# A change to a kernel

A Trainium2 kernel in raw Bass. Each change is traced through the code before it is run; then its result is given, and at the end why.

## The inputs

From the reference program:

~~~python
D_MODEL = 1024
BATCH = 1
SEQ = 256
DEPTH = 2
DEC_BATCH = 8
DEC_SEQ = 4
PAST_LEN = 256
PAGE_SIZE = 128
HEAD_DIM = 64
H_A = 8
H_B = 8
MIX_W_EVEN = (H_A + H_B) * HEAD_DIM
DIL_PATTERNS = ((128, 1), (512, 4), (2048, 16))
WINDOW_MAX = 2048
DIL_Q_BLOCK = 64
SB_Q_BLOCK = 128
SB_BIAS_INIT = -6.0
H_C = 4
DK_C = 128
DV_C = 128
H_D = 16
P_D = 64
N_D = 64
G_D = 4
D_INNER_D = H_D * P_D
CONV_W = 4
CONV_DIM = D_INNER_D + 2 * G_D * N_D
MIX_W_ODD = H_C * DV_C + D_INNER_D
IN_W_ODD = 2 * H_C * DK_C + 2 * H_C * DV_C + D_INNER_D + CONV_DIM + H_D
CHUNK = 64
D_FF = 2816
N_EXPERTS = 8
TOP_K = 2
D_FF_E = 3584
N_EVEN = (DEPTH + 1) // 2
N_ODD = DEPTH // 2
EPS = 1e-6
kernel_name = 'hybrid_dilated_stickbreak_hgrn2_mamba2_step'
~~~

The reference program's inputs, by name, type and shape:

~~~text
x_prompt: float32 [1, 256, 1024]
x_sample: float32 [8, 4, 1024]
cache_win_k: float32 [8, 1, 256, 8, 64]
cache_win_v: float32 [8, 1, 256, 8, 64]
cache_sb_k: float32 [20, 1, 128, 8, 64]
cache_sb_v: float32 [20, 1, 128, 8, 64]
page_table: int32 [8, 2]
state_hgrn: float32 [8, 1, 4, 128, 128]
state_ssm: float32 [8, 1, 16, 64, 64]
state_conv: float32 [8, 1, 3, 1536]
norm_mix_even: float32 [1, 1024]
w_in_even: float32 [1, 1024, 3072]
w_out_even: float32 [1, 1024, 1024]
sb_bias: float32 [1, 8]
norm_ffn_even: float32 [1, 1024]
w1_ffn: float32 [1, 1024, 2816]
w3_ffn: float32 [1, 1024, 2816]
w2_ffn: float32 [1, 2816, 1024]
norm_mix_odd: float32 [1, 1024]
w_in_odd: float32 [1, 1024, 4624]
hgrn_lb_logits: float32 [2, 512]
hgrn_gain: float32 [1, 512]
conv_w: float32 [1, 4, 1536]
conv_b: float32 [1, 1536]
dt_bias: float32 [1, 16]
a_log: float32 [1, 16]
d_skip: float32 [1, 16]
ssm_gain: float32 [1, 1024]
w_out_odd: float32 [1, 1536, 1024]
norm_ffn_odd: float32 [1, 1024]
w_router: float32 [1, 1024, 8]
we1: float32 [1, 8, 1024, 3584]
we3: float32 [1, 8, 1024, 3584]
we2: float32 [1, 8, 3584, 1024]
norm_final: float32 [1024]
~~~

## The kernel

This version passes the check below. Parts that the changes do not touch are left out, as marked.

~~~python
from contextlib import ExitStack
import concourse.bass as bass
import numpy as np
from concourse import mybir
F32 = mybir.dt.float32
F32R = mybir.dt.float32r
I32 = mybir.dt.int32
ALU = mybir.AluOpType
ACT = mybir.ActivationFunctionType
AX = mybir.AxisListType.X
P = 128
D = 1024
DC = D // P
TP = 256
NB, NT = 8, 4
# ... lines 16 to 51 left out
CC = 12
# ... lines 53 to 92 left out
    core = {k: np.asarray(v, np.float32) for k, v in c.items()}
# ... lines 94 to 106 left out
    al, on = [], []
# ... lines 108 to 127 left out
    at, out = 0, {}
# ... lines 129 to 132 left out
class Count:
    def __init__(self, sem):
        self.sem, self.total, self.base = sem, 0, 0
    def up(self, by=1):
        self.total += by
        return self.sem, by
    def at(self, n):
        assert self.base + n > 0
        return self.sem, self.base + n
    def all(self):
        return self.sem, self.total
class Kernel:
    def __init__(self, nc, ctx, ins, outs, core, attn):
        self.nc, self.ins, self.outs = nc, ins, outs
# ... lines 147 to 150 left out
        self.ps = ctx.enter_context(nc.psum_tensor("ps", [P, 8, 512], F32))
        self.residual = self.sb(ctx, "residual", [P, DC, T])
        self.act = self.sb(ctx, "act", [P, DC, T])
        self.core = self.sb(ctx, "core", [P, self.core_n])
# ... lines 155 to 158 left out
    def sb(self, ctx, name, shape, dt=F32):
        return ctx.enter_context(self.nc.sbuf_tensor(name, shape, dt))
# ... lines 161 to 332 left out
        at = slice(2 * n, 2 * n + 2)
# ... lines 334 to 486 left out
class RouterHead:
# ... lines 488 to 498 left out
        at = k.core_at["ssd_past"][0]
# ... lines 500 to 575 left out
    def choose(self, dve):
        k, lg, gt, eq, chosen = self.k, self.lg, self.gt, self.eq, self.chosen
        def then(ins):
            ins.then_inc(*self.step.up())
            dve.wait_ge(*self.step.all())
        dve.wait_ge(*self.step.all())
# ... lines 582 to 594 left out
def gemm_rows(k, tag, first, total, x, source=None, norm=None, head=None):
# ... lines 596 to 600 left out
    with ExitStack() as s:
# ... lines 602 to 607 left out
        with k.stage() as block:
# ... lines 609 to 629 left out
            def _(act):
                for h in range(len(halves)):
                    if source and h >= source.made:
                        act.wait_ge(*k.count("stored").all())
# ... lines 634 to 664 left out
def copy(eng, out, in_):
    return eng.copy(out, in_) if eng.engine == mybir.EngineType.Activation else eng.tensor_copy(out, in_)
def stage_load_qkv(k, qkv, keys, bias, bias8, pages):
# ... lines 668 to 672 left out
    with ExitStack() as s:
# ... lines 674 to 683 left out
        with k.stage() as block:
            sp_.start()
            @block.sync
            def _(sp):
# ... lines 688 to 695 left out
                k.landed[0], k.issued = k.count("block_loaded0").all(), 1
# ... lines 697 to 806 left out
def store_tokens(k, sp, src, outs, stored):
    for n, out in enumerate(outs):
        col = 512 * (n // 2)
        if n % 2 == 0:
            sp.dma_start(k.outs[out][0, 0].rearrange("(i p) h d -> p i (h d)", p=P), src[:, 0:2, col:col + 512]).then_inc(*stored.up(16))
        else:
            sp.dma_start(k.outs[out].rearrange("b a t h d -> (b a t) (h d)"), src[0:TS, 2, col:col + 512]).then_inc(*stored.up(16))
def stage_attention(k, qkv, v_tokens, k_tokens, keys, bias, bias8, pages):
# ... lines 815 to 818 left out
    with ExitStack() as s:
# ... lines 820 to 837 left out
        scored, taken, z_ready, exped, shifted, weighed, turned, copied, mixed, out = (k.count(n) for n in (
            "scored", "scores_taken", "z_ready", "exped", "shifted", "weighed", "turned", "copied", "mixed", "mixed_out"))
# ... lines 840 to 846 left out
        act_step, dve_step, v_stored = k.count("act_step"), k.count("dve_step"), k.count("stored")
# ... lines 848 to 850 left out
        with k.stage() as block:
            @block.sync
            def _(sp):
# ... lines 854 to 880 left out
                sp.wait_ge(*pages_in.all())
# ... lines 882 to 891 left out
            def _(pe):
# ... lines 893 to 993 left out
                pe.wait_ge(*k.count("tables_in").all())
                pe.wait_ge(*bias_in.all())
# ... lines 996 to 1026 left out
            def _(dve):
                def then(ins, sig=dve_step):
                    ins.then_inc(*sig.up())
                    dve.wait_ge(*sig.all())
# ... lines 1031 to 1131 left out
                dve.wait_ge(*k.count("tables_in").all())
# ... lines 1133 to 1173 left out
            def _(act):
                def then(ins, sig=act_step):
                    ins.then_inc(*sig.up())
                    act.wait_ge(*sig.all())
# ... lines 1178 to 1288 left out
def stage_ffn_up(k, x, hidden_hi, hidden_lo):
# ... lines 1290 to 1294 left out
    with ExitStack() as s:
# ... lines 1296 to 1299 left out
        with k.stage() as block:
# ... lines 1301 to 1305 left out
            def _(pe):
# ... lines 1307 to 1310 left out
                for m in range(2, FC):
# ... lines 1312 to 1315 left out
                    outs = [k.ps[:, 2 * (m % 4) + w, 0:T] for w in range(2)]
                    for w in range(2):
                        for c in range(DC):
                            pe.matmul(outs[w], hi[:, c, w, :], x[0][:, c, :], start=c == 0, stop=False)
                            pe.matmul(outs[w], hi[:, c, w, :], x[1][:, c, :], start=False, stop=False)
                    pe.wait_ge(*sp_.lo_done.at(m + 1))
                    for w in range(2):
                        for c in range(DC):
                            mm = pe.matmul(outs[w], lo[:, c, w, :], x[0][:, c, :], start=False, stop=c == DC - 1)
# ... lines 1325 to 1356 left out
IN_ODD_GROUPS = [(p,) if IN_ODD_ORDER[p] == DT else (p, p + 1)
                 for p in [*range(0, CC, 2), CC, *range(CC + 1, DT, 2)]]
def stage_in_odd(k, x, proj, conv_in, conv_in_s, dt, xc, hg, dta, par):
# ... lines 1360 to 1378 left out
    w = lambda j, c: k.vec[:, 60 + CC * j + c:61 + CC * j + c]
    bias = lambda c: k.vec[:, 108 + c:109 + c]
    outp = lambda c: xc[:, c, 0:TP]
    outs = xc[:, :, TP:T].rearrange("p c (b t) -> p c b t", t=NT)
    w_all = lambda j: k.vec[:, 60 + CC * j:60 + CC * j + CC].unsqueeze(2).unsqueeze(3).broadcast_to([P, CC, NB, NT])
    bias_all = k.vec[:, 108:108 + CC].unsqueeze(2).unsqueeze(3).broadcast_to([P, CC, NB, NT])
    tap_s = dta["tree"][:, 0:CC * TS].rearrange("p (c b t) -> p c b t", c=CC, t=NT)
    with ExitStack() as s:
# ... lines 1387 to 1390 left out
        with k.stage() as block:
# ... lines 1392 to 1414 left out
            def _(pe):
                sp_.start_products(pe, norm, x, [[sp_.tile(k.ps[:, 2 * h + j, 0:T], h, j) for j in range(2)] for h in range(2)], [[done] * 2] * 2)
                pe.wait_ge(*past_in.at(16))
                for c in range(CC):
# ... lines 1419 to 1447 left out
            def _(act):
                def then(ins):
                    ins.then_inc(*act_step.up())
                    act.wait_ge(*act_step.all())
# ... lines 1452 to 1501 left out
            def _(dve):
                def then(ins, sig=dve_step):
                    ins.then_inc(*sig.up())
                    dve.wait_ge(*sig.all())
# ... lines 1506 to 1516 left out
                def extra(g):
# ... lines 1518 to 1532 left out
                    if g == 6:
                        await_chunks(dve, range(X, DT))
                        dve.wait_ge(*placed.at(CC))
                        dve.wait_ge(*past.at(1))
                        dve.wait_ge(*past_turned.at(1))
                        then(dve.tensor_tensor(outs, conv_in_s[:, :, :, 0:NT], w_all(0), ALU.mult))
                        then(dve.tensor_tensor(outs, outs, bias_all, ALU.add))
                        for j in range(1, 4):
                            then(dve.tensor_tensor(tap_s, conv_in_s[:, :, :, j:j + NT], w_all(j), ALU.mult))
                            then(dve.tensor_tensor(outs, outs, tap_s, ALU.add), samples_tapped if j == 3 else dve_step)
# ... lines 1543 to 1556 left out
                        dve.wait_ge(*sigmoids.at(2))
                        then(dve.tensor_tensor(f, f, wide(rest), ALU.mult))
                        dve.tensor_tensor(f, f, wide(low), ALU.add).then_inc(*dve_step.up())
                        dve.tensor_tensor(keep, keep, wide(rest), ALU.mult).then_inc(*dve_step.up())
                    if g == 14:
                        await_chunks(dve, range(Q, Q + 4))
                        dve.wait_ge(*dve_step.all())
                        dve.tensor_tensor(hg["q"], proj[:, Q:Q + 4, :], f, ALU.mult).then_inc(*dve_step.up())
                        for h in (1, 2, 4, 8, 16, 32, 64):
                            pairs = decay[h][:, :, 0:(T if h <= 2 else TP) // h].rearrange("p c (b u) -> p c b u", u=2)
                            then(dve.tensor_tensor(decay[2 * h], pairs[:, :, :, 0], pairs[:, :, :, 1], ALU.mult))
                    if g == 15:
                        dve.tensor_copy(last[:, :, 0:3], conv_in[:, :, TP:TP + 3]).then_inc(*dve_step.up())
                        dve.tensor_copy(last[:, :, 3:27].rearrange("p c (b r) -> p c b r", r=3), conv_in_s[:, :, :, NT:NT + 3])\
                           .then_inc(*dve_step.up())
                norm.apply(dve)
                sp_.take_lo(dve, 0)
                sp_.take_lo(dve, 1)
                dve.wait_ge(*past_turned.at(1))
                dve.tensor_copy(conv_in_s[:, :, :, 0:3],
                                k.ps[:, 7, 0:24 * CC].rearrange("p (c b r) -> p c b r", c=CC, r=3)).then_inc(*past.up())
                half = 0
                for g, group in enumerate(IN_ODD_GROUPS):
                    if len(group) == 2:
                        if half:
                            sp_.take_lo(dve, half + 1)
                        half += 1
                    for p in group:
                        if p in on_dve:
                            dve.wait_ge(*done.at(p + 1))
                            leave(dve, p).then_inc(*out[1].up())
                    extra(g)
def stage_hgrn(k, proj, hg, mixed_out, dt, dta, par):
    q, v, gate = proj[:, Q:Q + 4, :], proj[:, V:V + 4, :], proj[:, G:G + 4, :]
    k0, q0, decay = hg["k"], hg["q"], dta["decay"]
    dtt, at_s, last = dta["tok"], dta["tok_s"], dta["last"]
    last_rows = mixed_out[:, 4:12, :].rearrange("p c t -> p (c t)")[0:27, 0:CC * P]
    last_turned, last_copied, last_stored, dt_turned, dt_copied = (k.count(x) for x in (
        "past_turned", "past_placed", "kv_stored", "d_turned", "d_copied"))
    written, small_in = k.count("vals_in").all(), k.count("keys_in2")
    dve_step = k.count("dve_step")
    with ExitStack() as s:
        kl = k.sb(s, "level_k", [P, 4, T])
        ql = k.sb(s, "level_q", [P, 4, T])
        att = k.sb(s, "att", [P, 9, P])
        attx = k.sb(s, "attx", [P, 4, P])
        vt = k.sb(s, "hgrn_v_tokens", [P, 2, 4 * P])
        vs = k.sb(s, "hgrn_v_samples", [P, P])
        kdt = k.sb(s, "kd_tokens", [P, 2, 4 * P])
        kds = k.sb(s, "kd_samples", [P, P])
        q_own = k.sb(s, "q_by_sample", [P, 4, T])
# ... lines 1608 to 1614 stand in the diff
                 "inter_taken", "state_dot", "state_new", "y_dot", "sq", "sum", "root", "out", "stored", "statep")
        n_ = {x: k.count(x) for x in names}
        attx_in = k.count("odd_tokens_copied")
        def halves(x, H, heads):
            x = x[:, heads, :]
            n = x.shape[1]
            if H <= 2:
                b = x.rearrange("p c (b u) -> p (c b) u", u=2 * H)
                return b[:, :, 0:H], b[:, :, H:2 * H]
            b = x[:, :, 0:TP].rearrange("p c (b u) -> p c b u", u=2 * H)
            return b[:, :, :, 0:H], b[:, :, :, H:2 * H]
        def decays(H, heads):
            x = decay[H][:, heads, :]
            n = x.shape[1]
            if H <= 2:
                b = x.rearrange("p c (b u) -> p (c b) u", u=2)
                return [b[:, :, i:i + 1].broadcast_to([P, n * T // (2 * H), H]) for i in range(2)]
            b = x[:, :, 0:TP // H].rearrange("p c (b u) -> p c b u", u=2)
            return [b[:, :, :, i:i + 1].broadcast_to([P, n, TP // (2 * H), H]) for i in range(2)]
        ALL, PAIRS = slice(0, 4), (slice(0, 2), slice(2, 4))
        tiles_of = lambda bank: k.ps[:, bank:bank + 3, :].rearrange("p i (c n) -> p (i c) n", n=P)
        prompt_of = lambda x: x.rearrange("p c t -> p (c t)")[:, 0:4 * TP]
        sample_of = lambda x: x.rearrange("p c t -> p (c t)")[:, 4 * TP:4 * T]
        by_head = lambda x: x.rearrange("p (c t) -> p c t", c=4)
        bank_of = lambda l: 3 * (l % 2)
        updated = lambda l, pair: n_["level_x"].at(2 if l == 1 else 2 + 4 * (l - 2) + 2 * pair + 2)
        dotted = lambda l, pair: n_["level_dot"].at(2 * l + pair + 1)
        SIDE = (6, 7)
        with k.stage() as block:
            @block.sync
            def _(sp):
                sp.dma_start(state[:, :, :, :].rearrange("p b c v -> p (b c) v"),
                               k.ins["state_hgrn"].rearrange("b a c k v -> k (b a c) v")).then_inc(*n_["state_in"].up(16))
                sp.wait_ge(*written)
                load_rows(k, sp, dta, 0)
                load_rows(k, sp, dta, 1)
                heads = dta["rows_s_dram"].ap().rearrange("(J q u) t -> q J u t", J=2, q=4)
                for q4 in range(4):
                    sp.dma_start(dta["rows_s"][TS * q4:TS * q4 + TS, :, :, :], heads[q4].unsqueeze(0).broadcast_to([TS, 2, 2, TS])).then_inc(*small_in.up(16))
                heads = dta["rows_s_dram"].ap().rearrange("(j u) t -> u j t", u=2)
                for u in range(2):
                    sp.dma_start(dta["ebc"][64 * u:64 * u + 64, :, :], heads[u].unsqueeze(0).broadcast_to([64, 8, TS])).then_inc(*small_in.up(16))
                dta["rows_s_in"] = small_in.all()
# ... lines 1658 to 1671 stand in the diff
                    ins.then_inc(*sig.up())
                    dve.wait_ge(*sig.all())
                def first_update():
                    (a1, _), (_, b2) = halves(k0, 1, ALL), halves(q0, 1, ALL)
                    (k1, _), (_, q2) = halves(kl, 1, ALL), halves(ql, 1, ALL)
                    d1, d2 = decays(1, ALL)
                    dve.tensor_tensor(k1, a1, d2, ALU.mult).then_inc(*n_["level_x"].up())
                    dve.tensor_tensor(q2, b2, d1, ALU.mult).then_inc(*n_["level_x"].up())
                def update(l):
                    H = 1 << (l - 1)
                    for pair, heads in enumerate(PAIRS):
                        dve.wait_ge(*dotted(l - 1, 1 if H <= 2 else pair))
                        k1, q2 = halves(kl, H, heads)[0], halves(ql, H, heads)[1]
                        d1, d2 = decays(H, heads)
                        dve.tensor_tensor(k1, k1, d2, ALU.mult).then_inc(*n_["level_x"].up())
                        dve.tensor_tensor(q2, q2, d1, ALU.mult).then_inc(*n_["level_x"].up())
                def gather(l):
                    dve.wait_ge(*dotted(l, 1))
                    m0, _ = k.core_at["level"]
                    mask = k.core[:, m0 + P * l:m0 + P * l + P].bitcast(I32)
                    n = 9 if l <= 1 else 8
                    then(dve.copy_predicated(att[:, 0:n, :], mask.unsqueeze(1).broadcast_to([P, n, P]), tiles_of(bank_of(l))[:, 0:n, :]),
                         n_["level_in"])
                def new_state(i):
                    hf, c = i // 4, i % 4
                    dve.wait_ge(*n_["state_dot"].at(i + 1))
                    for b in range(4 * hf, 4 * hf + 4):
                        last = TP // 4 + b
                        ins = dve.scalar_tensor_tensor(state[:, b, c, :], state[:, b, c, :], decay[4][:, c, last:last + 1],
                                                       k.ps[:, SIDE[i % 2], P * (b % 4):P * (b % 4) + P], ALU.mult, ALU.add)
                    ins.then_inc(*n_["state_new"].up())
                first_update()
                dve.wait_ge(*n_["halves_kept"].at(2))
                dve.wait_ge(*n_["diag_dot"].at(1))
                then(dve.tensor_tensor(att[:, :, :], tiles_of(5)[:, 0:9, :],
                                       k.const("ident").unsqueeze(1).broadcast_to([P, 9, P]), ALU.mult), n_["level_in"])
                gather(0)
                for l in range(2, 8):
                    update(l)
                    if l < 5:
                        gather(l - 1)
                    if l >= 5:
                        new_state(2 * (l - 5))
                        new_state(2 * (l - 5) + 1)
                k1, d2 = halves(kl, P, ALL)[0], decays(P, ALL)[1]
                dve.wait_ge(*dotted(7, 1))
                dve.tensor_tensor(k1, k1, d2, ALU.mult).then_inc(*n_["kd_done"].up())
                new_state(6)
                new_state(7)
                rp, rss = by_head(prompt_of(rs)), by_head(sample_of(rs))
                out = mixed_out[:, 0:4, :]
# ... lines 1723 to 1735 left out
            def _(act):
# ... lines 1737 to 1739 left out
                    src = tiles_of(bank_of(l))
                    for a in range(0, P, 2 * H):
                        ins = act.copy(att[a:a + H, 0:8, a + H:a + 2 * H], src[a:a + H, 0:8, a + H:a + 2 * H])
                    ins.then_inc(*n_["blocks_in"].up())
                def take_last(n):
                    act.wait_ge(*last_turned.at(n + 1))
                    act.copy(last_rows[:, 512 * n:512 * n + 512], k.ps[0:27, (2, 5, 2)[n], :]).then_inc(*last_copied.up())
                act.preload_act_table_set(LOG_EXP)
                act.copy(halves(kl, 1, ALL)[1], halves(k0, 1, ALL)[1]).then_inc(*n_["halves_kept"].up())
                act.copy(halves(ql, 1, ALL)[0], halves(q0, 1, ALL)[0]).then_inc(*n_["halves_kept"].up())
                for n, dst in enumerate((vt[:, 0, :], vt[:, 1, :], vs[:, :])):
                    act.wait_ge(*n_["tokens_turned"].at(n + 1))
                    act.copy(dst, k.ps[:, (6, 7, 6)[n], 0:dst.shape[1]]).then_inc(*n_["tokens_copied"].up())
                act.wait_ge(*updated(2, 1))
                act.wait_ge(*n_["zeroed"].at(1))
                own = q_own[:, :, :].rearrange("p c (b u) -> p c b u", u=TS + NT)[:, :, :, 0:NT]
                act.copy(own, ql[:, :, TP:T].rearrange("p c (b t) -> p c b t", t=NT)).then_inc(*n_["qe_done"].up())
                act.wait_ge(*n_["kd_turned"].at(1))
                act.copy(kds[:, :], k.ps[:, 6, 0:P]).then_inc(*n_["kd_copied"].up())
                act.wait_ge(*n_["tokens_copied"].at(3))
                for b in range(NB):
                    ins = act.mul(vbd[:, b, :], vs[:, :], k.const("batch_of")[:, b:b + 1])
                ins.then_inc(*n_["by_sample"].up())
                act.wait_ge(*n_["inter_dot"].at(1))
                act.copy(from_state[:, :], k.ps[:, 7, 0:P]).then_inc(*n_["inter_taken"].up())
                act.wait_ge(*n_["level_in"].at(5))
                take_blocks(4)
                take_blocks(5)
                act.wait_ge(*dt_turned.at(1))
                act.copy(dtt[:, :, :], k.ps[:, 5, 0:96].rearrange("p (i n) -> p i n", i=2)).then_inc(*dt_copied.up())
                for w in range(4):
                    r = slice(TS * w, TS * w + TS)
                    act.copy(at_s[r, :, :, :], k.ps[r, 5, 96:144].rearrange("p (m J q u) -> p q m J u", m=3, J=2, q=4)[:, w]).then_inc(*dt_copied.up())
                take_last(0)
                take_last(1)
                take_blocks(6)
                take_last(2)
                act.wait_ge(*dotted(7, 1))
                act.copy(attx[:, :, :], k.ps[:, 3, :].rearrange("p (c n) -> p c n", c=4)).then_inc(*attx_in.up())
                act.wait_ge(*n_["kd_turned"].at(2))
                act.copy(kdt[:, 1, :], k.ps[:, 5, :]).then_inc(*n_["kd_copied"].up())
                for n, dst in enumerate((prompt_of(sq)[:, 0:512], prompt_of(sq)[:, 512:1024], sample_of(sq))):
                    act.wait_ge(*n_["y_dot"].at(n + 1))
                    act.activation(dst, k.ps[:, n, 0:dst.shape[1]], ACT.Square, scale=P ** -0.5).then_inc(*n_["sq"].up())
                act.wait_ge(*n_["kd_turned"].at(3))
                act.copy(kdt[:, 0, :], k.ps[:, 4, :]).then_inc(*n_["kd_copied"].up())
                for n, dst in enumerate((prompt_of(rs)[:, 0:512], prompt_of(rs)[:, 512:1024], sample_of(rs))):
                    act.wait_ge(*n_["sum"].at(n + 1))
                    act.activation(dst, k.ps[:, 3 + (0, 2, 1)[n], 0:dst.shape[1]], ACT.Ln, bias=EPS).then_inc(*n_["root"].up())
# ... lines 1789 to 1795 stand in the diff
                tile = lambda x, c, i: x[:, c, P * i:P * i + P]
                def samples_dot(bank, x1, x2):
                    for c in range(4):
                        mm = pe.matmul(k.ps[TS * c:TS * c + TS, bank, 0:P], x1[:, c, TP:T], x2[:, :, TP:T], start=True, stop=True,
                                       skip_group_check=True)
                    return mm
                def turn_samples(bank, x):
                    for c in range(4):
                        mm = pe.matmul(k.ps[TS * c:TS * c + TS, bank, 0:P], x[:, c, TP:T], ident, start=True, stop=True, skip_group_check=True)
                    return mm
                def turn_tokens(bank, x, i):
                    for c in range(4):
                        mm = pe.transpose(k.ps[:, bank, P * c:P * c + P], tile(x, c, i), ident)
                    return mm
                def dot(l):
                    H, bank = 1 << l, bank_of(l)
                    x1, x2 = (kl, ql) if l else (k0, q0)
                    if l == 1:
                        pe.wait_ge(*n_["halves_kept"].at(2))
                        pe.wait_ge(*n_["level_in"].at(1))
                    if 2 <= l < 6:
                        pe.wait_ge(*n_["level_in"].at(l))
                    if l >= 6:
                        pe.wait_ge(*n_["blocks_in"].at(l - 5))
                    for pair, heads in enumerate(PAIRS):
                        if l:
                            pe.wait_ge(*updated(l, pair))
                        for c in range(heads.start, heads.stop):
                            if H == P:
                                mm = pe.matmul(k.ps[:, bank, P * c:P * c + P], tile(x1, c, 0), tile(x2, c, 1), start=True, stop=True)
                                continue
                            for i in range(2):
                                mm = pe.matmul(k.ps[:, bank + i, P * c:P * c + P], tile(x1, c, i), tile(x2, c, i), start=True, stop=True)
                        if H <= 2 and pair:
                            mm = samples_dot(bank + 2, x1, x2)
                        mm.then_inc(*n_["level_dot"].up())
                def state_samples(i):
                    hf, c = i // 4, i % 4
                    if i == 0:
                        pe.wait_ge(*n_["by_sample"].at(1))
                        pe.wait_ge(*n_["kd_copied"].at(1))
                        pe.wait_ge(*n_["inter_taken"].at(1))
                    if i >= 2:
                        pe.wait_ge(*n_["state_new"].at(i - 1))
                    r = slice(TS * c, TS * c + TS)
                    pe.matmul(k.ps[:, SIDE[i % 2], :], kds[r, :], vbd[r, 4 * hf:4 * hf + 4, :], start=True, stop=True).then_inc(*n_["state_dot"].up())
                def turn_last(n):
                    for c in range(4):
                        mm = pe.transpose(k.ps[0:27, (2, 5, 2)[n], P * c:P * c + P], last[:, 4 * n + c, :], ident)
                    mm.then_inc(*last_turned.up())
# ... lines 1846 to 1918 left out
                pe.wait_ge(*n_["state_new"].at(8))
                k.warm(pe, 7, 6)
def load_rows(k, sp, dta, n):
    landed = k.count(f"keys_in{n % 2}")
    rows = dta["rows_dram"].ap()[4 * n:4 * n + 4, :].unsqueeze(0).broadcast_to([P, 4, TP])
    sp.dma_start(dta["rows"][:, n % 2, :, :], rows).then_inc(*landed.up(16))
    dta["rows_in"].append(landed.all())
def stage_ssd(k, proj, xc, dta, mixed_out, source):
    dtt, at_s, rows, rows_s, ebc = (dta[x] for x in ("tok", "tok_s", "rows", "rows_s", "ebc"))
    first_out = 4
    dve_step = k.count("dve_step")
    with ExitStack() as s:
        xt = k.sb(s, "x_tokens", [P, 2, D])
        xs = k.sb(s, "x_samples", [P, 2, 2, P])
        bt = k.sb(s, "b_tokens", [P, 2, 256])
        bs = k.sb(s, "b_samples", [P, 2, 64])
        gm = k.sb(s, "cb", [P, 4, 384])
        gms = k.sb(s, "cb_samples", [P, 2, TS])
        dec = [k.sb(s, f"decay{n}", [P, 2, 384]) for n in range(2)]
        decs = k.sb(s, "decay_samples", [P, 2, 2, TS])
        sc = [k.sb(s, f"scores{n}", [P, 2, 384]) for n in range(2)]
        k.sb(s, "room_for_weights", [P, 192])
        state = k.sb(s, "ssm_state", [P, NB, 8, 64])
        statep = k.sb(s, "ssm_state_p", [P, 8, 64])
        act_flat = k.act[:, :, :].rearrange("p c t -> p (c t)")
        own_n = NB * (2 * TS + NT) + TS
        c_own = act_flat[:, 0:2 * own_n].rearrange("p (g n) -> p g n", g=2)
        ys, inter = (act_flat[:, 2 * own_n + 8 * TS * i:2 * own_n + 8 * TS * i + 8 * TS].rearrange("p (j t) -> p j t", j=8) for i in range(2))
        y_tok = act_flat[:, 2 * own_n + 16 * TS:2 * own_n + 16 * TS + 2 * P].rearrange("p (w n) -> p w n", w=2)
        spare = proj[:, 0:16, :].rearrange("p c t -> p (c t)")
        stT = spare[:, 0:4096].rearrange("p (b q n) -> p b q n", b=NB, q=4)
        xw = spare[:, 0:2048].rearrange("p (i d) -> p i d", i=2)
        bbd = spare[:, 2048:3072].rearrange("p (g b n) -> p g b n", g=2, b=NB)
        names = ("state_in", "tokens_turned", "cb_dot", "cb_copied", "diff", "exp", "scores", "y_dot", "y_taken",
                 "st_turned", "st_copied", "ebc_exp", "inter_dot", "inter_tok", "inter_taken", "zeroed", "placed", "xw", "by_sample",
                 "state_dot", "state_new", "statep", "stored", "scaled", "sq", "sum", "mean", "root", "out")
        n_ = {x: k.count(x) for x in names}
        x_taken, b_taken = k.count("tokens_copied"), k.count("odd_tokens_copied")
        diff_s, exp_s, scores_s, y_dot_s, ys_done = (k.count(x) for x in ("shifted_s", "exped_s", "scored_s", "mixed_s", "out_s"))
        def slot(j):
            return 4 * (j // 4) + 2 * (j % 2) + (j // 2) % 2
        def parts(x):
            y = x[:, :, :, :].rearrange("p b (J w v) n -> p b J w v n", w=2, v=2)
            return [y[:, :, :, w, v, :].rearrange("p b J n -> p (b J) n") for v in range(2) for w in range(2)]
        def dram_parts(x):
            y = x.rearrange("b a (J v w u) p n -> v w (u p) (b a J) n", v=2, w=2, u=2)
            return [y[v, w] for v in range(2) for w in range(2)]
        half = lambda n: slice(64 * n, 64 * n + 64)
        quarter = lambda q: slice(TS * q, TS * q + TS)
        STATE_BANKS = (7, 0, 1, 2, 3, 4, 7, 0)
# ... lines 1969 to 1974 stand in the diff
                    sp.wait_ge(*n_["diff"].at(2 * n + 2))
                    load_rows(k, sp, dta, 2 + n)
                sp.wait_ge(*n_["statep"].at(1))
                sp.dma_start(k.outs[12][0, 0].rearrange("(j u) p n -> (u p) j n", u=2), statep[:, :, :]).then_inc(*n_["stored"].up(16))
                for n, (src, dst) in enumerate(zip(parts(state), dram_parts(k.outs[13]))):
                    sp.wait_ge(*n_["state_new"].at(5 + n))
                    sp.dma_start(dst, src).then_inc(*n_["stored"].up(16))
            @block.tensor
            def _(pe):
                ident = k.const("ident")
                def y_prompt(j):
                    pe.wait_ge(*n_["scores"].at(j + 1))
                    if j >= 2:
                        pe.wait_ge(*n_["y_taken"].at(j - 1))
                    m, bank = sc[j % 2], 5 + j % 2
                    for u in range(2):
                        pe.matmul(k.ps[half(u), bank, 0:TP], xt[:, 0, half(2 * j + u)], m[:, u, 0:TP], start=True, stop=False, skip_group_check=True)
                    for u in range(2):
                        mm = pe.matmul(k.ps[half(u), bank, P:TP], xt[:, 1, half(2 * j + u)], m[:, u, TP:TP + P], start=False, stop=True,
                                       skip_group_check=True)
                    mm.then_inc(*n_["y_dot"].up())
                def turn_states(b):
                    if b == 0:
                        pe.wait_ge(*n_["state_in"].at(64))
                        pe.wait_ge(*x_taken.at(5))
                        pe.wait_ge(*b_taken.at(3))
                        pe.wait_ge(*n_["cb_copied"].at(6))
                    if b >= 4:
                        pe.wait_ge(*n_["st_copied"].at(b - 3))
                    for q in range(4):
                        mm = pe.transpose(k.ps[:, b % 4, P * q:P * q + P], state[:, b, 2 * q:2 * q + 2, :].rearrange("p v n -> p (v n)"), ident)
                    mm.then_inc(*n_["st_turned"].up())
                def state_samples(i):
                    if i == 0:
                        pe.wait_ge(*n_["by_sample"].at(1))
                        pe.wait_ge(*n_["xw"].at(3))
                        pe.wait_ge(*n_["statep"].at(1))
                        pe.wait_ge(*ys_done.at(1))
                    if i >= 6:
                        pe.wait_ge(*n_["state_new"].at(i - 5))
                    r = quarter(i % 4)
                    pe.matmul(k.ps[:, STATE_BANKS[i], :], xs[r, 1, i // 4, :], bbd[r, i // 4, :, :], start=True, stop=True)\
                      .then_inc(*n_["state_dot"].up())
                for n in range(4):
                    for c in range(4):
                        mm = pe.transpose(k.ps[:, n, P * c:P * c + P], xc[:, 4 * (n % 2) + c, P * (n // 2):P * (n // 2) + P], ident)
                    mm.then_inc(*n_["tokens_turned"].up())
                for g in range(4):
                    r, b, c = half(g % 2), xc[:, 8 + g // 2, :], xc[:, 10 + g // 2, :]
                    pe.matmul(k.ps[:, 4 + g, 0:TP], b[r, 0:P], c[r, 0:TP], start=True, stop=True)
# ... lines 2025 to 2081 left out
                                       start=i == 0, stop=i == 1)
                mm.then_inc(*n_["state_dot"].up())
                y_prompt(5)
                y_prompt(6)
                for i in range(4):
                    state_samples(i)
                y_prompt(7)
                for i in range(4, 8):
                    state_samples(i)
                pe.wait_ge(*n_["state_new"].at(6))
                for g in range(4):
                    pe.wait_ge(*n_["sq"].at(2 * g + 3))
                    for u in range(2):
                        mm = pe.matmul(k.ps[:, 1 + g, 0:T], k.const("ones"), dta["sq"][:, 2 * g + u, :], start=u == 0, stop=u == 1)
                    mm.then_inc(*n_["sum"].up())
            @block.vector
            def _(dve):
                def then(ins, sig=dve_step):
                    ins.then_inc(*sig.up())
                    dve.wait_ge(*sig.all())
                def score(j):
                    m = sc[j % 2]
                    dve.wait_ge(*n_["exp"].at(j + 1))
                    if j >= 2:
                        dve.wait_ge(*n_["y_dot"].at(j - 1))
                    dve.tensor_tensor(m[:, :, :], dec[j % 2][:, :, :], gm[:, j // 2, :].unsqueeze(1).broadcast_to([P, 2, 384]), ALU.mult)\
                       .then_inc(*n_["scores"].up())
                def take(j):
                    y = mixed_out[:, first_out + j, 0:TP]
                    dve.wait_ge(*n_["y_dot"].at(j + 1))
                    then(dve.scalar_tensor_tensor(y, xc[:, j, 0:TP], dta["skip"][:, j:j + 1], k.ps[:, 5 + j % 2, 0:TP], ALU.mult, ALU.add), n_["y_taken"])
                    dve.tensor_tensor(y, y, proj[:, Z + j, 0:TP], ALU.mult).then_inc(*n_["scaled"].up())
                def by_head(x):
                    return x.rearrange("p (h n) -> p h n", n=64)
                def decay_state(j):
                    at = state[:, :, slot(j), :]
                    last = ebc[:, j, NT - 1:TS:NT].unsqueeze(2).broadcast_to([P, NB, 64])
                    dve.tensor_tensor(at, at, last, ALU.mult).then_inc(*dve_step.up())
                def new_state(i):
                    at = state[:, :, slot(i), :]
                    dve.wait_ge(*n_["state_dot"].at(i + 2))
                    dve.tensor_tensor(at, at, k.ps[:, STATE_BANKS[i], :].rearrange("p (b n) -> p b n", b=NB), ALU.add).then_inc(*n_["state_new"].up())
                for n in range(4):
                    i, u = n // 2, n % 2
                    dve.wait_ge(*n_["tokens_turned"].at(n + 1))
                    dt = dtt[:, i, 16 + 8 * u:24 + 8 * u].unsqueeze(2).broadcast_to([P, 8, 64])
                    dve.tensor_tensor(by_head(xt[:, i, 512 * u:512 * u + 512]), by_head(k.ps[:, n, :]), dt, ALU.mult).then_inc(*x_taken.up())
                mask = k.const("ssd_past")
                for g in range(4):
                    dve.wait_ge(*n_["cb_dot"].at(g + 1))
                    dve.tensor_tensor(gm[:, g, :], k.ps[:, 4 + g, 0:384], mask, ALU.mult).then_inc(*n_["cb_copied"].up())
                dve.wait_ge(*n_["cb_copied"].at(4))
                score(0)
                dve.wait_ge(*n_["tokens_turned"].at(5))
                dts = at_s[:, 1, :, :].rearrange("p J u -> p (J u)").unsqueeze(2).broadcast_to([P, 4, 64])
                dve.tensor_tensor(by_head(xs[:, 0, :, :].rearrange("p J n -> p (J n)")), by_head(k.ps[:, 0, 0:TP]), dts, ALU.mult).then_inc(*x_taken.up())
                dve.wait_ge(*n_["cb_dot"].at(5))
                for n in range(2):
                    r = half(n)
                    dve.tensor_tensor(gms[r, :, :], k.ps[r, 3 + n, 0:2 * TS].rearrange("p (J t) -> p J t", J=2),
                                      k.const("ssd_past_s")[r, :].unsqueeze(1).broadcast_to([64, 2, TS]), ALU.mult).then_inc(*n_["cb_copied"].up())
                score(1)
                dve.wait_ge(*n_["zeroed"].at(1))
                for par in range(2):
                    r, step = half(par), 2 * TS + NT
                    dve.tensor_copy(c_own[r, :, TS * par:TS * par + NB * step].rearrange("p g (b z) -> p g b z", b=NB)[:, :, :, 0:NT],
                                    xc[r, 10:12, TP:T].rearrange("p g (b t) -> p g b t", t=NT)).then_inc(*n_["placed"].up())
                dve.wait_ge(*dta["last_stored"])
                take(0)
                score(2)
                take(1)
                dve.wait_ge(*exp_s.at(1))
                dve.wait_ge(*n_["cb_copied"].at(6))
                dve.tensor_tensor(decs[:, :, :, :], decs[:, :, :, :], gms[:, :, :].unsqueeze(2).broadcast_to([P, 2, 2, TS]), ALU.mult)\
                   .then_inc(*scores_s.up())
                score(3)
                take(2)
                dve.wait_ge(*x_taken.at(5))
                wend = at_s[:, 2, :, :].rearrange("p J u -> p (J u)").unsqueeze(2).broadcast_to([P, 4, 64])
                dve.wait_ge(*n_["inter_tok"].at(1))
                for i in range(2):
                    w = dtt[:, i, 32:48].unsqueeze(2).broadcast_to([P, HM, 64])
                    dve.tensor_tensor(by_head(xw[:, i, :]), by_head(xt[:, i, :]), w, ALU.mult).then_inc(*n_["xw"].up())
                dve.tensor_tensor(by_head(xs[:, 1, :, :].rearrange("p J n -> p (J n)")), by_head(xs[:, 0, :, :].rearrange("p J n -> p (J n)")), wend,
                                  ALU.mult).then_inc(*n_["xw"].up())
                score(4)
                take(3)
                dve.wait_ge(*n_["ebc_exp"].at(1))
                dve.wait_ge(*n_["inter_dot"].at(1))
                by_jj = lambda x: x[:, :, :].rearrange("p (z w) t -> p w z t", w=2)
                then(dve.tensor_tensor(by_jj(inter), k.ps[:, 0, 0:TP].rearrange("p (w z t) -> p w z t", w=2, t=TS), by_jj(ebc), ALU.mult))
                dve.tensor_tensor(ys[:, :, :], xc[:, 0:8, TP:T], dta["skip"][:, :].unsqueeze(2).broadcast_to([P, 8, TS]), ALU.mult).then_inc(*dve_step.up())
                dve.wait_ge(*y_dot_s.at(1))
                by_q = lambda x: x[:, :, :].rearrange("p (J q) t -> p q J t", q=4)
                then(dve.tensor_tensor(by_q(inter), by_q(inter), k.ps[:, 1:5, 0:2 * TS].rearrange("p q (J t) -> p q J t", J=2), ALU.add), ys_done)
                then(dve.tensor_tensor(ys[:, :, :], ys[:, :, :], inter[:, :, :], ALU.add))
                dve.tensor_tensor(mixed_out[:, first_out:first_out + 8, TP:T], ys[:, :, :], proj[:, Z:Z + 8, TP:T], ALU.mult).then_inc(*n_["scaled"].up())
                score(5)
                take(4)
                dve.wait_ge(*n_["st_turned"].at(NB))
                score(6)
                for j in range(8):
                    decay_state(j)
                take(5)
                score(7)
                take(6)
                dve.wait_ge(*dve_step.all())
# ... lines 2189 to 2203 left out
            def _(act):
# ... lines 2205 to 2221 left out
                def square(j):
                    act.wait_ge(*n_["scaled"].at(j + 1 + (j >= 4)))
                    act.activation(dta["sq"][:, j, 0:TP], mixed_out[:, first_out + j, 0:TP], ACT.Square).then_inc(*n_["sq"].up())
# ... lines 2225 to 2257 left out
                act.copy(statep[:, :, :], k.ps[:, 7, :].rearrange("p (j n) -> p j n", j=8)).then_inc(*n_["statep"].up())
# ... lines 2259 to 2261 left out
                act.activation(dta["sq"][:, 0:8, TP:T], mixed_out[:, first_out:first_out + 8, TP:T], ACT.Square).then_inc(*n_["sq"].up())
# ... lines 2263 to 2276 left out
    at = r % DOWN_SLOTS
# ... lines 2278 to 2284 left out
def stage_experts(k, moe, head):
# ... lines 2286 to 2288 left out
    I = ITEMS
    raw, table, pick = (moe[x] for x in ("raw", "table", "pick"))
    lg, chosen, sums = head.lg, head.chosen, head.sums
    with ExitStack() as s:
# ... lines 2293 to 2335 left out
        vals_in, rows_in, added, squared, ready, rooted, done, stored = (k.count(x) for x in (
            "vals_in", "rows_in", "residual_added", "squared", "mean", "root", "normed", "stored"))
# ... lines 2338 to 2349 left out
        with k.stage() as block:
            xn_in = stored.at(48)
            @block.sync
            def _(sp):
# ... lines 2354 to 2403 left out
                for i, (a, n) in enumerate(TILES):
                    sp.wait_ge(*done.at(i + 1))
                    dst = k.outs[0][0, a:a + n, :] if i < 2 else k.outs[1].rearrange("b t d -> (b t) d")
                    sp.dma_start(dst, rows[i]).then_inc(*stored.up(16))
                sp.wait_ge(*stored.at(96))
# ... lines 2409 to 2519 left out
            def _(dve):
# ... lines 2521 to 2524 left out
                def then(ins, sig=dve_step):
                    ins.then_inc(*sig.up())
                    dve.wait_ge(*sig.all())
# ... lines 2528 to 2572 left out
                dve.wait_ge(*dve_step.all())
# ... lines 2574 to 2666 left out
            def _(act):
# ... lines 2668 to 2677 left out
                for i, (a, n) in enumerate(TILES):
                    act.wait_ge(*xn_made.at(4 * i + 4))
                    act.dma_start(moe["xn_dram"].ap()[a:a + n, :], tok[0:n, i, :]).then_inc(*stored.up(16))
# ... lines 2681 to 2717 left out
def program(nc, ins, outs, core, attn):
    with ExitStack() as ctx:
        k = Kernel(nc, ctx, ins, outs, core, attn)
        with ExitStack() as early:
# ... lines 2722 to 2739 left out
            with ExitStack() as s:
# ... lines 2741 to 2743 left out
                xc = flat[:, 24 * T:36 * T].rearrange("p (c t) -> p c t", c=CC)
# ... lines 2745 to 2747 left out
                dta = {"acum": acum, "wend": wend, "tok": k.sb(s, "dt_tokens", [P, 2, 48]),
                       "skip": k.sb(s, "skip", [P, 8]), "sq": k.act, "tok_s": k.sb(s, "dt_samples", [P, 3, 2, 2]), "rows_in": [],
                       "rows_dram": nc.dram_tensor("decay_rows", [HM, TP], F32), "rows_s_dram": nc.dram_tensor("decay_rows_s", [HM, TS], F32)}
                right = ExitStack()
                tree = right.enter_context(nc.sbuf_tensor("decay_tree", [P, CC * P], F32, side="right"))
# ... lines 2753 to 2758 left out
                dta["last"] = tree[:, at:at + 27 * CC].rearrange("p (c n) -> p c n", c=CC)
# ... lines 2760 to 2762 left out
                with ExitStack() as c:
                    conv_in = k.sb(c, "conv_in", [P, CC, TP + 3])
                    conv_in_s = k.sb(c, "conv_in_s", [P, CC, NB, NT + 3])
# ... lines 2766 to 2768 left out
                mixed_out = k.sb(s, "mixed_out", [P, 12, T])
                stage_hgrn(k, proj, hg, mixed_out, dt, dta, par)
                right.close()
                with ExitStack() as c:
                    parts = parts_of(k, c, "_hgrn_out", 4)
                    source = SplitInput(k, mixed_out, 12, parts)
                    stage_ssd(k, proj, xc, dta, mixed_out, source)
                    head = RouterHead(k, dta["rows"][:, :, :, :].rearrange("p a b t -> p (a b t)"), flat)
                    gemm_rows(k, "_out_odd", 35, 12, None, source, GroupNorm(k, mixed_out[:, 4:12, :], k.act[:, 0:4, :]), head)
        with ExitStack() as s:
            moe = {"raw": k.sb(s, "item_raw", [P, 3, 256]),
# ... lines 2780 to 2782 left out
                   "xn_dram": nc.dram_tensor("xn_rows", [T, D], F32), "y_dram": nc.dram_tensor("y_rows", [2 * T + CAP, D], F32)}
# ... lines 2784 to 2792 left out
def kernel(**inputs):
# ... lines 2794 to 2798 left out
    core, attn = shape_constants()
    arrays, ins, outs = {}, {}, []
# ... lines 2801 to 2807 left out
    for i, shape in enumerate(_OUTS):
        outs.append(nc.dram_tensor(f"out_{i}_dram", shape, F32, kind="ExternalOutput").ap())
    program(nc, ins, outs, core, attn)
    r = _run(nc, [arrays], core_ids=[0])
    return tuple(r.results[0][f"out_{i}_dram"] for i in range(len(_OUTS)))
~~~

## The check

Each version is built for the chip and then run in the instruction-level simulator with its race detector on. The run must end, and the outputs must be finite and agree with the reference within bounds. A version can fail by a data race, a semaphore race, a deadlock, NaN or inf, wrong values, a read of memory that it has not written, or a refusal by the build. The simulator fills memory that was never written with NaN and refuses most reads of bytes that still belong to an earlier tile.

## Change 1, to the kernel above

~~~diff
--- before.py
+++ after.py
@@ -1608,7 +1608,7 @@
         vbd = k.sb(s, "v_by_sample", [P, NB, P])
         from_state = k.sb(s, "y_from_state", [P, P])
         state = k.sb(s, "hgrn_state", [P, NB, 4, P])
-        statep = k.sb(s, "hgrn_state_p", [P, 4, P])
+        statep = mixed_out[:, 4:12, :].rearrange("p c t -> p (c t)")[:, CC * P:CC * P + 4 * P].rearrange("p (c v) -> p c v", c=4)
         sq, rs = k0, q0
         names = ("halves_kept", "level_x", "level_dot", "level_in", "blocks_in", "diag_dot", "state_in", "tokens_turned", "tokens_copied",
                  "kd_done", "kd_turned", "kd_copied", "by_sample", "qe_done", "zeroed", "inter_dot",
@@ -1658,14 +1658,13 @@
                 sp.wait_ge(*last_copied.at(3))
                 sp.dma_start(k.outs[14][0, 0], last_rows[0:3, :]).then_inc(*last_stored.up(16))
                 sp.dma_start(k.outs[15].rearrange("b a r c -> (b a r) c"), last_rows[3:27, :]).then_inc(*last_stored.up(16))
-                dta["last_stored"] = last_stored.all()
                 for hf in range(2):
                     sp.wait_ge(*n_["state_new"].at(4 * hf + 4))
                     sp.dma_start(k.outs[11][4 * hf:4 * hf + 4].rearrange("b a c k v -> k (b a c) v"),
                                  state[:, 4 * hf:4 * hf + 4, :, :].rearrange("p b c v -> p (b c) v")).then_inc(*n_["stored"].up(16))
                 sp.wait_ge(*n_["statep"].at(1))
-                sp.dma_start(k.outs[10][0, 0].rearrange("c k v -> k c v"), statep[:, :, :]).then_inc(*n_["stored"].up(16))
-                sp.wait_ge(*n_["stored"].at(48))
+                sp.dma_start(k.outs[10][0, 0].rearrange("c k v -> k c v"), statep).then_inc(*last_stored.up(16))
+                dta["states_stored"], dta["last_stored"] = n_["stored"].all(), last_stored.all()
             @block.vector
             def _(dve):
                 def then(ins, sig=dve_step):
@@ -1789,7 +1788,7 @@
                     act.wait_ge(*n_["root"].at(2 * n + 1))
                     act.activation(dst, dst, ACT.Exp, scale=-0.5).then_inc(*n_["root"].up())
                 act.wait_ge(*n_["state_dot"].at(9))
-                act.copy(statep[:, :, :], k.ps[:, 6, :].rearrange("p (c v) -> p c v", c=4)).then_inc(*n_["statep"].up())
+                act.copy(statep, k.ps[:, 6, :].rearrange("p (c v) -> p c v", c=4)).then_inc(*n_["statep"].up())
             @block.tensor
             def _(pe):
                 ident = k.const("ident")
@@ -1969,6 +1968,7 @@
         with k.stage() as block:
             @block.sync
             def _(sp):
+                sp.wait_ge(*dta["states_stored"])
                 for dst, src in zip(parts(state), dram_parts(k.ins["state_ssm"])):
                     sp.dma_start(dst, src).then_inc(*n_["state_in"].up(16))
                 for n in range(2):
~~~

### Trace

1. Hunks in order.
   - (a) `statep` in `stage_hgrn` leaves its own tensor for a view of `mixed_out[:, 4:12, :]`, flat columns `CC * P` to `CC * P + 4 * P`.
   - (b) Sync's early `dta["last_stored"]` goes. The `statep` store now counts on `last_stored` ("kv_stored"). `sp.wait_ge(*n_["stored"].at(48))` is removed, and two totals are passed on in `dta`.
   - (c) The ACT copy uses the new view, from PSUM bank 6.
   - (d) Sync in `stage_ssd` first waits `states_stored`.

2. Does the view fit? T = 256 + 32 = 288, so chunks 4 to 11 hold 8 * 288 = 2304 columns. `last_rows` takes 0 to 1535 on 27 partitions and `statep` takes 1536 to 2047. They are disjoint and inside the tensor. The ACT copy writes fp32 SBUF from PSUM in shape [P, 4, 128] on both sides, which is legal.

3. Who else writes those columns? In hgrn, `out = mixed_out[:, 0:4, :]` stays in chunks 0 to 3. In ssd, `take(j)` writes `mixed_out[:, first_out + j, 0:TP]`; flat column 1536 is in chunk 4 + 5. `dve.wait_ge(*dta["last_stored"])` stands before `take(0)`, and the sample write comes later on the same queue. That wait closes the region.

4. Are the counts right? Three DMAs raise `last_stored` by 16 each, 48 above its base, and `.all()` is taken after the third. Two state stores make `stored` 32 above base, and `states_stored` asks for all of it. Each wait needs every increment issued so far on its semaphore, so a later DMA cannot stand in for an earlier one. The ssd sync adds to `stored` only after its wait.

5. What went with the removed wait? It held sync inside hgrn until both `hgrn_state` stores had finished reading. Now sync's last wait is `statep`, an ACT copy that says nothing of the stores. Issue is not completion for a DMA; the Trainium skill page on DMA gives the full semaphore count as the proof. The stage's exit code is left out, but carrying `last_stored` across stages shows that stores are meant to outlive it.

6. Where do the freed bytes lie? Hgrn offsets per partition: `kl`, `ql`, `att` 3 * 4608 = 13824; `attx` 15872; `vt` 19968; `vs` 20480; `kdt` 24576; `kds` 25088; `q_own` 29696; `vbd` 33792; `from_state` 34304. So `hgrn_state` is 34304 to 50688.

7. What does ssd put there? From the same base come `parts_of(k, c, "_hgrn_out", 4)` and `SplitInput`, X bytes, bodies unseen. Then `xt` 8192, `xs` 10240, `bt` 12288, `bs` 12800, `gm` 18944, `gms` 19200, `dec` 25344, `decs` 25856, `sc` 32000, room 32768, then `ssm_state` to 49152, each end plus X. With X = 0 only `ssm_state` and the `statep` after it would touch the old state.

8. Is X small? Splitting four chunks of T fp32 columns needs 4 * 288 * 4 = 4608 bytes for one part, 9216 for hi and lo. At X = 9216 `sc[0]` is 35072 to 38144, inside `hgrn_state`. At 4608 `sc[1]` is 33536 to 36608, partly inside. Any X above 2304 puts part of `sc` there. The exact X is unseen, yet the split operand makes it probable.

9. Are the early writers ordered after the stores? `score(0)` waits `exp` 1, then writes `sc[0]`; `score(1)` waits `exp` 2 and writes `sc[1]`; both precede even the `last_stored` wait. The rows for the first exps were loaded in hgrn by `load_rows` 0 and 1. `gm` waits `cb_dot`, which comes from PE products of `xc`. No printed wait on `states_stored` exists outside sync.

10. Is `ssm_state` itself safe? Its loads are issued by sync behind the new wait, and `turn_states(0)` waits `state_in` 64. This side is covered. Ssd's `statep` is copied by ACT late, behind products that use the state and small buffers; its lines are partly unseen.

11. Weighing: the view, counts and ssd state loads close. The open place is the outgoing read of `hgrn_state` against DVE (and perhaps ACT) writes of `sc`, `decs` or `dec` in reused bytes. The stores may be done in time, but nothing printed orders them. The forecast is a data race, limited by the unseen X and the unseen stage exit.

Verdict before the run: it fails with a data race (chance of passing: 35 in 100).

### Result

The version failed with a data race.

~~~text
RaceCondition: Single-core race (core 0)
WRITE(decay1) without proper synchronization with prior op READ(hgrn_state) that updates stored to 80, but this WRITE only waited on stored >= 64. The prior op is SDMA packets on HWDGE queue of SP (qSPDynamicHW) engines 0,1,2,3,4,5,6,7,8,9,10,11,12,13,14,15 (#132 on engine 0).
Prior Instruction I-6740 :  SP DMACopy wait:S[state_new]>=4 out=[dt.float32@out_11_dram_set:[[128, 128], [16384, 16], [1, 128]]] in=[dt.float32@hgrn_state_set:[[4096, 128], [128, 16], [1, 128]]] queue=qSPDynamicHW mode=Copy oob_is_err=True cce_op=AluOpType.bypass single_packet=False ant_dge_precooked=True  update:S[stored]+=16
Current Instruction I-7617 : ACT Activation out=[dt.float32@decay1_set+640:[[768, 128], [1, 128]]] in=[dt.float32@decay_rows_all_set+896:[[2048, 128], [1, 128]], dt.float32@dt_tokens_set+51:[[96, 128], [1, 1]], -1, 0] func=ActivationFunctionType.Relu  update:S[diff]++1
~~~

## Trying a fix

Steps 5 and 9 found it: ACT's write of `decay1` in `stage_ssd` waited for `stored` 64, while the first `hgrn_state` store raises it to 80. The full count of both stores, 96, must precede stage exit, which likely holds back every writer, including `sc` and `decs`.

~~~diff
--- before.py
+++ after.py
@@ -1666,4 +1666,5 @@
                 sp.dma_start(k.outs[10][0, 0].rearrange("c k v -> k c v"), statep).then_inc(*last_stored.up(16))
                 dta["states_stored"], dta["last_stored"] = n_["stored"].all(), last_stored.all()
+                sp.wait_ge(*dta["states_stored"])
             @block.vector
             def _(dve):
~~~

The wait asks for both state stores, 32 above the base, before sync leaves `stage_hgrn`, as the removed wait did for three. The `statep` view and its store across the stage stay, guarded by `last_stored` before `take(0)`. Both stores are already issued, so no deadlock is expected. The later sync wait becomes redundant but harmless. What remains is an unseen reader or writer of `mixed_out` or `kv_stored`, a small risk. Chance of passing: 88 in 100.

The patched version passed the check.

The run confirms that holding sync until both state stores land removes the reported race; the patched version was not run on a chip. It adds more order than needed: likely all engines wait at the stage exit, so of the three state stores only that of `statep` can still overlap `stage_ssd`. "must precede stage exit" is too strong: waits in `stage_ssd` that order every overlapping write, ACT's of `decay1` and `decs` and DVE's of `sc` and `decs` alike, after the full count would suffice. One wait just before ACT's write of `decay1` need not do: `score(0)` waits only for `exp` 1 and may write `sc[0]` earlier. That exit holds back other engines is a guess at left-out code. Step 9 followed only DVE's writes; ACT as a writer comes from step 11's "perhaps ACT".

## Why change 1 failed

The deciding rule is that of the Trainium skill's page on DMA: a DMA's issue does not prove it finished; its full semaphore count does, here the reading of its source included. Before the change, `sp.wait_ge(*n_["stored"].at(48))` gave that proof for all three stores before sync left the stage; that the other engines could not write the freed bytes sooner rests on the stage exit, whose code is left out. A chip has no such order either, so out_11 could be corrupted there; that is not run.

The trace in hindsight. The forecast was right. Steps 5 and 9 decided it, and both hold: the lost wait protected the reuse of `hgrn_state`, and no printed wait on `states_stored` stood outside sync. Step 8 rested on a guess for X. By the printed shapes the reported write ends at byte 25344 + X, so reaching 34304 needs X above 8960: the 4608 alternative falls and 9216 fits. At that X the `sc` overlap is real as well, and the patched version likely orders it at the stage exit. The view, the counts and the `ssm_state` loads, closed in steps 2 to 4 and 10, are unchanged in the patched version.

To carry over. When a change moves the wait on a store's completion from the end of one stage into the next, lay out both stages' buffers in bytes and check that every engine writing over the stored buffer, not just the one reloading it, is ordered after the full count.
